# A change to a kernel

A Trainium2 kernel in Tile for eight cores. Each change is traced through the code before it is run; then its result is given, and at the end why.

## The inputs

From the reference program:

~~~python
D_MODEL = 1024
BATCH = 1
SEQ = 512
DEPTH = 1
CHUNK = 64
N_META = 16
PAD_FRONT = (-N_META) % CHUNK
CONV_DIM = D_MODEL
CONV_WIDTH = 31
M_HEADS = 4
M_DV = D_MODEL // M_HEADS
M_DK = M_DV // 2
M_DIM = M_HEADS * M_DV
QK_SCALE = M_DK ** -0.5
N_EXPERTS = 32
TOP_K = 4
D_FF = D_MODEL
SWIGLU_ALPHA = 1.702
SWIGLU_LIMIT = 7.0
MOE_BLOCK = 128
NORM_EPS = 1e-5
NEG_GATE = -1.0e4
GLU_OFF = 0
Q_OFF = GLU_OFF + 2 * CONV_DIM
K_OFF = Q_OFF + M_HEADS * M_DK
V_OFF = K_OFF + M_HEADS * M_DK
I_OFF = V_OFF + M_DIM
F_OFF = I_OFF + M_HEADS
O_OFF = F_OFF + M_HEADS
GC_OFF = O_OFF + M_DIM
GM_OFF = GC_OFF + D_MODEL
N_IN = GM_OFF + D_MODEL
kernel_name = 'hybrid_conformer_mlstm_moe_block'
_drawn_inputs = setup_float32
def setup_float32(seed: int = 0) -> dict:
    key = jax.random.key(0)
    ks = jax.random.split(key, 24)
    D = D_MODEL
    nrm = jax.random.normal
    b_in = 0.02 * nrm(ks[4], (DEPTH, N_IN), jnp.float32)
    b_in = b_in.at[:, F_OFF:O_OFF].add(jnp.linspace(3.0, 6.0, M_HEADS))
    return {
        'x': nrm(ks[0], (BATCH, SEQ, D), jnp.float32),
        'meta_tokens': nrm(ks[1], (N_META, D), jnp.float32),
        'norm_mix_g': 1.0 + 0.02 * nrm(ks[2], (DEPTH, D), jnp.float32),
        'w_in': nrm(ks[3], (DEPTH, D, N_IN), jnp.float32) * D ** -0.5,
        'b_in': b_in,
        'conv_dw_w': nrm(ks[5], (DEPTH, CONV_WIDTH, CONV_DIM), jnp.float32) * CONV_WIDTH ** -0.5,
        'conv_dw_b': 0.02 * nrm(ks[6], (DEPTH, CONV_DIM), jnp.float32),
        'conv_ln_g': 1.0 + 0.02 * nrm(ks[7], (DEPTH, CONV_DIM), jnp.float32),
        'conv_ln_b': 0.02 * nrm(ks[8], (DEPTH, CONV_DIM), jnp.float32),
        'conv_pw_w': nrm(ks[9], (DEPTH, CONV_DIM, D), jnp.float32) * CONV_DIM ** -0.5,
        'conv_pw_b': 0.02 * nrm(ks[10], (DEPTH, D), jnp.float32),
        'mlstm_norm_g': 1.0 + 0.02 * nrm(ks[11], (DEPTH, M_DIM), jnp.float32),
        'mlstm_out_w': nrm(ks[12], (DEPTH, M_DIM, D), jnp.float32) * M_DIM ** -0.5,
        'w_out': nrm(ks[13], (DEPTH, D, D), jnp.float32) * D ** -0.5,
        'norm_ffn_g': 1.0 + 0.02 * nrm(ks[14], (DEPTH, D), jnp.float32),
        'router_w': nrm(ks[15], (DEPTH, D, N_EXPERTS), jnp.float32) * D ** -0.5,
        'router_b': 0.01 * nrm(ks[16], (DEPTH, N_EXPERTS), jnp.float32),
        'expert_w1': nrm(ks[17], (DEPTH, N_EXPERTS, D, 2 * D_FF), jnp.float32) * D ** -0.5,
        'expert_b1': 0.02 * nrm(ks[18], (DEPTH, N_EXPERTS, 2 * D_FF), jnp.float32),
        'expert_w2': nrm(ks[19], (DEPTH, N_EXPERTS, D_FF, D), jnp.float32) * D_FF ** -0.5,
        'expert_b2': 0.02 * nrm(ks[20], (DEPTH, N_EXPERTS, D), jnp.float32),
        'final_norm_g': 1.0 + 0.02 * nrm(ks[21], (D,), jnp.float32),
    }
def setup_float32(seed=0):
    import zlib
    import numpy as np
    out = dict(_drawn_inputs(seed))
    spreads = {}
    factors = {'expert_b1': 5.495, 'expert_b2': 6.268, 'final_norm_g': 2.746}
    for name, (base, spread) in spreads.items():
        noise = np.random.default_rng([zlib.crc32(name.encode()), seed]).standard_normal(out[name].shape)
        drawn = base * np.exp(spread * noise) if base else spread * noise
        out[name] = jnp.asarray(drawn.astype(out[name].dtype))
    for name, factor in factors.items():
        out[name] = (out[name] * factor).astype(out[name].dtype)
    return out
def setup_inputs():
    return {k: jnp.asarray(v).astype(jnp.bfloat16) for k, v in setup_float32(0).items()}
~~~

## The kernel

This version passes the check below. Parts that the changes do not touch are left out, as marked.

~~~python
import concourse.bass as bass
from concourse import mybir
import concourse.tile as tile
BF = mybir.dt.bfloat16
F32 = mybir.dt.float32
ACT = mybir.ActivationFunctionType
ALU = mybir.AluOpType
AX = ("core_a", "core_b", "hbm")
G8 = [list(range(8))]
D = 1024
# ... lines 11 to 17 stand in the diff
    return {
        "conv_dw_w": (None, None, AX),
        "conv_dw_b": (None, AX),
        "conv_ln_g": (None, AX),
        "conv_ln_b": (None, AX),
        "conv_pw_w": (None, None, AX),
        "conv_pw_b": (None, AX),
        "mlstm_norm_g": (None, AX),
        "mlstm_out_w": (None, None, AX),
        "w_out": (None, None, AX),
        "router_w": (None, AX, None),
        "expert_w1": (None, AX, None, None),
        "expert_b1": (None, AX, None),
        "expert_w2": (None, AX, None, None),
        "expert_b2": (None, AX, None),
    }
def kernel(tc, ins, outs):
    nc = tc.nc
    V, S, P, PE = nc.vector, nc.scalar, nc.gpsimd, nc.tensor
    out = outs[0]
# ... lines 38 to 43 stand in the diff
        wp = st.enter_context(tc.sbuf_pool(name="wp", bufs=1))
        fst = ExitStack()
        fr_ = fst.enter_context(tc.sbuf_pool(name="fr", bufs=1))
        tmp = fst.enter_context(tc.sbuf_pool(name="tmp", bufs=1))
        psA = st.enter_context(tc.psum_pool(name="psA", bufs=2))
        psB = st.enter_context(tc.psum_pool(name="psB", bufs=4))
        def z2(name="z2"):
            return psA.tile([128, 2, 512], F32, name=name, tag="z2")
        def bank(name="bk", dt=F32, shape=None):
# ... lines 53 to 126 stand in the diff
                tc.add_manual_dep(ins_.ins, prev[-2].ins.name,
                                  mybir.DependencyInfo(mybir.DependencyClass.Sync, mybir.DependencyReason.DATA),
# ... lines 129 to 145 stand in the diff
        onesb = cst.tile([128, 128], BF, name="onesb")
        V.memset(onesf[:], 1.0)
        V.memset(onesb[:], 1.0)
        P.affine_select(out=identf[:], in_=onesf[:], pattern=[[-1, 128]], compare_op=ALU.is_equal, fill=0.0,
                        base=0, channel_multiplier=1)
        V.tensor_copy(ident[:], identf[:])
        trif = cst.tile([128, 128], F32, name="trif")
        P.affine_select(out=trif[:], in_=onesf[:], pattern=[[1, 128]], compare_op=ALU.is_ge, fill=0.0,
                        base=0, channel_multiplier=-1)
        tris = cst.tile([128, 128], BF, name="tris")
        P.affine_select(out=tris[:], in_=onesb[:], pattern=[[1, 128]], compare_op=ALU.is_gt, fill=0.0,
# ... lines 157 to 159 left out
        big = cst.tile([128, 128], F32, name="big")
        P.affine_select(out=big[:], in_=zf[:], pattern=[[1, 128]], compare_op=ALU.is_ge, fill=1e30,
                        base=0, channel_multiplier=-1)
        pair = cst.tile([128, 64, 2], F32, name="pair")
        P.affine_select(out=pair[:], in_=onesf[:].rearrange("p (a b) -> p a b", b=2), pattern=[[-2, 64], [0, 2]],
                        compare_op=ALU.is_ge, fill=0.0, base=0, channel_multiplier=1)
        P.affine_select(out=pair[:], in_=pair[:], pattern=[[2, 64], [0, 2]],
                        compare_op=ALU.is_ge, fill=0.0, base=1, channel_multiplier=-1)
        iot = cst.tile([128, C], BF, name="iot")
        P.iota(iot[:], pattern=[[1, C]], base=0, channel_multiplier=0, allow_small_or_imprecise_dtypes=True)
        mhalf = cst.tile([128, 4], F32, name="mhalf")
        V.memset(mhalf[:], -0.5)
        o256 = cst.tile([128, 128], BF, name="o256")
# ... lines 173 to 198 stand in the diff
            ms = tmp.tile([128, 1], F32, name="ms", bufs=2)
# ... lines 200 to 211 stand in the diff
                for k in range(8):
                    PE.matmul(z[:, hh, 0:264], lhsT=w[:, k], rhs=uT[:, k, hh * 264:(hh + 1) * 264],
                              start=(k == 0), stop=(k == 7))
            return z[:, :, 0:264]
        def zx(w):
            z = bank("zx")
# ... lines 218 to 242 stand in the diff
        tot = cst.tile([128, 5], F32, name="tot")
        V.tensor_copy(tot[:], fps[:, 8:13])
        incl = cst.tile([128, 5], F32, name="incl")
        V.tensor_tensor_scan(incl[:], onesf[:, 0:5], tot[:], 0.0, op0=ALU.mult, op1=ALU.add)
        Fc = cst.tile([128, 5], F32, name="Fc")
        V.tensor_copy(Fc[:, 0:1], fps[:, 0:1])
        V.tensor_tensor(Fc[:, 1:5], fps[:, 1:5], incl[:, 0:4], op=ALU.add)
        ac = cst.tile([128, 5], F32, name="ac")
        V.tensor_tensor(ac[:], gif[:, :, 0], Fc[:], op=ALU.subtract)
        abc = z2("abc")
        fbc = bank("fbc")
        acb = tmp.tile([128, 5, 128], F32, name="acb", tag="bcb", bufs=2)
        fcb = tmp.tile([128, 5, 128], F32, name="fcb", tag="bcb", bufs=2)
        V.tensor_copy(acb[:], ac[:].unsqueeze(2).broadcast_to([128, 5, 128]))
# ... lines 257 to 270 stand in the diff
        flo = fr_.tile([128, TX], F32, name="flo", tag="t_gm")
        V.scalar_tensor_tensor(flo[:], fbc[:], -1.0, Mx, op0=ALU.mult, op1=ALU.subtract)
# ... lines 273 to 368 stand in the diff
        stv = sts[:].rearrange("p (b t) -> p b t", t=2)
        mu = cst.tile([128, 4], F32, name="mu")
        V.tensor_scalar(mu[:], stv[:, :, 0], 1.0 / D, None, op0=ALU.mult)
        var = cst.tile([128, 4], F32, name="var")
        V.tensor_tensor(var[:], mu[:], mu[:], op=ALU.mult)
        V.scalar_tensor_tensor(var[:], stv[:, :, 1], 1.0 / D, var[:], op0=ALU.mult, op1=ALU.subtract)
        V.tensor_scalar(var[:], var[:], 0.0, EPS, op0=ALU.max, op1=ALU.add)
        rl = cst.tile([128, 4], F32, name="rl")
        P.tensor_tensor(rl[:], var[:], mhalf[:, 0:4], op=ALU.pow)
        V.tensor_tensor(mu[:], mu[:], rl[:], op=ALU.mult)
        mub = tmp.tile([128, 4, 128], F32, name="mub", tag="f", bufs=3)
        rlb = tmp.tile([128, 4, 128], F32, name="rlb", tag="f", bufs=3)
        V.tensor_copy(mub[:], mu[:].unsqueeze(2).broadcast_to([128, 4, 128]))
        V.tensor_copy(rlb[:], rl[:].unsqueeze(2).broadcast_to([128, 4, 128]))
        mups, rlps = bank("mups"), bank("rlps")
        for b in range(4):
            PE.matmul(mups[:, b * 128:(b + 1) * 128], lhsT=mub[:, b], rhs=identf[:], start=True, stop=True)
            PE.matmul(rlps[:, b * 128:(b + 1) * 128], lhsT=rlb[:, b], rhs=identf[:], start=True, stop=True)
        V.tensor_tensor(c32[:], c32[:], rlps[:], op=ALU.mult)
        V.tensor_tensor(c32[:], c32[:], mups[:], op=ALU.subtract)
        th = tmp.tile([128, TX], F32, name="th", tag="f", bufs=3)
        S.activation(th[:], c32[:], ACT.Tanh, scale=HLNG, bias=HLNB)
        V.tensor_scalar(c32[:], c32[:], col(R_LNG), col(R_LNB), op0=ALU.mult, op1=ALU.add)
        yc = fr_.tile([128, TX], BF, name="yc", tag="t_cb")
        V.scalar_tensor_tensor(yc[:], th[:], 1.0, c32[:], op0=ALU.add, op1=ALU.mult)
        ycg = cst.tile([128, 8, TX], BF, name="ycg", tag="slC")
        allgather(ycg[:], yc[:], "R p f -> S p R f", "s2")
        cv = bank("cv")
        for k in range(8):
            PE.matmul(cv[:], lhsT=wpw[:, k], rhs=ycg[:, k], start=(k == 0), stop=(k == 7))
        mc = fr_.tile([128, TX], F32, name="mc", tag="t_og")
        V.tensor_scalar(mc[:], cv[:], 0.5, col(R_PWB), op0=ALU.mult, op1=ALU.add)
        V.tensor_tensor(mc[:], mc[:], sgc[:], op=ALU.mult)
        ml = bank("ml")
        for k in range(8):
            PE.matmul(ml[:], lhsT=wow[:, k], rhs=hmg[:, k], start=(k == 0), stop=(k == 7))
        t2 = tmp.tile([128, TX], F32, name="t2", tag="f", bufs=3)
        V.tensor_tensor(t2[:], ml[:], sgm[:], op=ALU.mult)
        mx = fr_.tile([128, TX], BF, name="mx", tag="t_mx")
        V.tensor_tensor(mx[:], t2[:], mc[:], op=ALU.add)
        mg = cst.tile([128, 8, TX], BF, name="mg", tag="slB")
        allgather(mg[:], mx[:], "R p f -> S p R f", "s3")
        V.tensor_scalar(rwg[:], rw[:], 0.0, None, op0=ALU.add)
        fcol = cst.tile([128, 1], F32, name="fcol")
        V.tensor_copy(fcol[:], colsf[:, bass.ds(pidv + R_FG, 1)])
        V.tensor_scalar(rwg[:], rwg[:], fcol[:], None, op0=ALU.mult)
        hp = bank("hp")
        for b in range(4):
            for k in range(8):
                PE.matmul(hp[:, b * 128:(b + 1) * 128], lhsT=mg[:, k, b::4], rhs=wot[:, k], start=(k == 0), stop=(k == 7))
        h32 = cst.tile([128, 4, 128], F32, name="h32")
        V.tensor_tensor(h32[:], hp[:].rearrange("p (b c) -> p b c", b=4), xs[:], op=ALU.add)
        hb = cst.tile([128, 4, 128], BF, name="hb")
        S.copy(hb[:], h32[:])
        hg = cst.tile([128, 8, 4, 128], BF, name="hg", tag="slC")
# ... lines 424 to 433 left out
        lg = bank("lg")
        for b in range(4):
            PE.matmul(lg[:, b * 32:(b + 1) * 32], lhsT=hTs[:, b], rhs=rwg[:], start=True, stop=True)
        V.tensor_copy(lp[:, :, 0:32], lg[:, 0:128].rearrange("p (b e) -> p b e", b=4))
        lr = cst.tile([128, 8, 132], F32, name="lr")
        allgather(lr[:], lp[:].rearrange("p b e -> p (b e)"), "R p f -> S p R f", "s5")
        fst.close()
        mo = st.enter_context(tc.sbuf_pool(name="mo", bufs=1, reuse_waits="tile"))
        mt = st.enter_context(tc.sbuf_pool(name="mt", bufs=2, reuse_waits="tile"))
        hres = mo.tile([128, 4, D], BF, name="hres")
        P.memset(hres[:], 0.0)
        V.tensor_copy(hres[:, :, bass.ds(pidv * 128, 128)], hb[:])
        ls = cst.tile([128, 4, 33], F32, name="ls")
        V.tensor_reduce(ls[:].rearrange("p b e -> p (b e)"), lr[:].rearrange("p r f -> p f r"),
                        axis=mybir.AxisListType.X, op=ALU.add)
        rst = cst.tile([128, 4], F32, name="rst")
        V.tensor_scalar(rst[:], ls[:, :, 32], 1.0 / D, EPS, op0=ALU.mult, op1=ALU.add)
        P.tensor_tensor(rst[:], rst[:], mhalf[:, 0:4], op=ALU.pow)
        lo_ = cst.tile([128, 4, 32], F32, name="lo_")
        V.tensor_tensor(lo_[:], ls[:, :, 0:32], rst[:].unsqueeze(2).broadcast_to([128, 4, 32]), op=ALU.mult)
        V.tensor_tensor(lo_[:], lo_[:], rb[:].unsqueeze(1).broadcast_to([128, 4, 32]), op=ALU.add)
# ... lines 455 to 458 left out
        V.tensor_tensor(mk[:], lo_[:], mx8[:, :, 3:4].broadcast_to([128, 4, 32]), op=ALU.is_ge)
        ex = cst.tile([128, 4, 32], F32, name="ex")
        V.tensor_tensor(ex[:], lo_[:], mx8[:, :, 0:1].broadcast_to([128, 4, 32]), op=ALU.subtract)
        S.activation(ex[:], ex[:], ACT.Exp)
        V.tensor_tensor(ex[:], ex[:], mk[:], op=ALU.mult)
        den = cst.tile([128, 4], F32, name="den")
        V.tensor_reduce(den[:], ex[:], axis=mybir.AxisListType.X, op=ALU.add)
        V.reciprocal(den[:], den[:])
        mkl = cst.tile([128, 4, 4], BF, name="mkl")
        V.tensor_copy(mkl[:], mk[:, :, bass.ds(pidv * 4, 4)])
        gl = cst.tile([128, 4, 4], F32, name="gl")
        V.tensor_tensor(gl[:], ex[:, :, bass.ds(pidv * 4, 4)], den[:].unsqueeze(2).broadcast_to([128, 4, 4]), op=ALU.mult)
        pp = bank("pp")
        PE.matmul(pp[:, 0:16], lhsT=tris[:], rhs=mkl[:].rearrange("p b e -> p (b e)"), start=True, stop=True)
        PE.matmul(pp[:, 16:32], lhsT=onesb[:], rhs=mkl[:].rearrange("p b e -> p (b e)"), start=True, stop=True)
        bt = cst.tile([128, 5, 4], F32, name="bt")
        V.memset(bt[:, 0], 0.0)
        for b in range(4):
            V.tensor_tensor(bt[:, b + 1], bt[:, b], pp[:, 16 + 4 * b:20 + 4 * b], op=ALU.add)
        pos = cst.tile([128, 4, 4], F32, name="pos")
        V.tensor_tensor(pos[:], pp[:, 0:16].rearrange("p (b e) -> p b e", b=4), bt[:, 0:4], op=ALU.add)
        V.scalar_tensor_tensor(pos[:], pos[:], 1.0, mkl[:], op0=ALU.add, op1=ALU.mult)
        V.tensor_scalar(pos[:], pos[:], -1.0, None, op0=ALU.add)
        Sm = mo.tile([128, 4, 4, C], BF, name="Sm")
        Gm = mo.tile([128, 4, 4, C], BF, name="Gm")
        for e in range(4):
            for b in range(4):
                V.tensor_scalar(Sm[:, b, e], iot[:], pos[:, b, e:e + 1], rst[:, b:b + 1], op0=ALU.is_equal, op1=ALU.mult)
# ... lines 487 to 494 stand in the diff
            for b in range(4):
                PE.matmul(xp[:], lhsT=hg[:, k, b], rhs=Sm[:, b].rearrange("p e c -> p (e c)"), start=(b == 0), stop=(b == 3))
            if k % 2:
                S.mul(X[:, k].rearrange("p e c -> p (e c)"), xp[:], col(R_FG + k))
# ... lines 499 to 525 stand in the diff
                V.scalar_tensor_tensor(actT[:, g * 4:(g + 1) * 4], ll[:], 1.0, gg[:], op0=ALU.add, op1=ALU.mult)
            for dh in range(2):
                yp_ = bank("yp_")
# ... lines 529 to 564 stand in the diff
~~~

## The check

Each version is built for the chip and then run in the instruction-level simulator with its race detector on. The run must end, and the outputs must be finite and agree with the reference within bounds. A version can fail by a data race, a semaphore race, a deadlock, NaN or inf, wrong values, a read of memory that it has not written, or a refusal by the build. The simulator fills memory that was never written with NaN and refuses most reads of bytes that still belong to an earlier tile. Tile gives a tile its slot at its first write; tiles of one tag take their slots in the order in which the code first writes them, while other ready work may be reordered; a deadlock over slots is found when the kernel is built. The race detector takes semaphore waits and drains, with what follows from them, as order. Queue order serves between TensorE's matmuls and transposes, except in the row-tile case below; on another engine it does not order a compute instruction's write after an earlier compute instruction's read, whatever the distance. It also counts as data races, when nothing orders them, two engines on one PSUM bank and 32-partition quadrant, reads included; two matmuls from different row tiles of one tiling mode into one bank and quadrant; and two Pool instructions in which different Q7 cores both read or both write the same 16 partitions, the cores being counted from each operand's start partition. A wait on an engine's compute instruction covers its earlier compute instructions. Most reads of SBUF or PSUM bytes last written under another tensor's name are refused, padding included.

## Change 1, to the kernel above

~~~diff
--- before.py
+++ after.py
@@ -11,7 +11,8 @@
 T = 528
 TX = 512
 EPS = 1e-5
-C = 128
+C = 112
+NCH = 24
 Q_OFF, K_OFF, V_OFF, I_OFF = 2048, 2560, 3072, 4096
 F_OFF, O_OFF, GC_OFF, GM_OFF = 4100, 4104, 5128, 6152
 def input_shard_spec():
@@ -38,6 +39,8 @@
     pid = nc.sync.partition_id()
     head = nc.sync.snap(pid // 2)
     pidv = nc.vector.partition_id()
+    headv = nc.vector.snap(pidv // 2)
+    subv = nc.vector.snap(pidv % 2)
     from contextlib import ExitStack
     with ExitStack() as st:
         cst = st.enter_context(tc.sbuf_pool(name="cst", bufs=1))
@@ -53,74 +56,66 @@
             return psB.tile(shape or [128, 512], dt, name=name, tag="b")
         hx = fr_.tile([128, 5, D], BF, name="hx", tag="hx")
         x0 = ins["x"][0]
-        nc.sync.dma_start(out=hx[0:16, 0], in_=ins["meta_tokens"][:, :])
-        nc.sync.dma_start(out=hx[16:128, 0], in_=x0[0:112])
-        nc.scalar.dma_start(out=hx[:, 1:3], in_=x0[112:368].rearrange("(b p) d -> p b d", p=128))
-        nc.sync.dma_start(out=hx[:, 3], in_=x0[368:496])
-        nc.scalar.dma_start(out=hx[0:16, 4], in_=x0[496:512])
+        xb = x0.rearrange("(b p) d -> p b d", p=128)
+        nc.sync.dma_start(out=hx[:, 1], in_=xb[:, 0])
+        nc.scalar.dma_start(out=hx[:, 2], in_=xb[:, 1])
+        nc.sync.dma_start(out=hx[:, 3:5], in_=xb[:, 2:4])
+        nc.scalar.dma_start(out=hx[0:16, 0], in_=ins["meta_tokens"][:, :])
         gmix = fr_.tile([128, D], BF, name="gmix", tag="t_gm")
-        nc.sync.dma_start(out=gmix[:], in_=ins["norm_mix_g"][0:1, :].broadcast_to([128, D]))
+        nc.scalar.dma_start(out=gmix[:], in_=ins["norm_mix_g"][0:1, :].broadcast_to([128, D]))
         w_in = ins["w_in"][0].rearrange("(k p) c -> p k c", p=128)
+        b_in = ins["b_in"]
         def wcols(name, off, n=128):
             t = fr_.tile([128, 8, n], BF, name=name)
             nc.sync.dma_start(out=t[:], in_=w_in[:, :, bass.ds(off, n)])
             return t
-        wif = cst.tile([128, 8, 2], BF, name="wif")
-        nc.sync.dma_start(out=wif[:, :, 0:1], in_=w_in[:, :, bass.ds(head + I_OFF, 1)])
-        nc.sync.dma_start(out=wif[:, :, 1:2], in_=w_in[:, :, bass.ds(head + F_OFF, 1)])
+        NR = 100
+        rows = cst.tile([NR, 128], BF, name="rows")
+        (R_DW, R_DWB, R_LNG, R_LNB, R_PWB, R_MNG, R_FG, R_B1, R_B2) = (0, 31, 32, 33, 34, 35, 36, 44, 76)
+        nc.sync.dma_start(out=rows[0:31], in_=ins["conv_dw_w"][0])
+        nc.sync.dma_start(out=rows[R_B1:R_B1 + 32], in_=b_in[0, 0:4096].rearrange("(r c) -> r c", c=128))
+        nc.sync.dma_start(out=rows[R_B2:R_B2 + 24], in_=b_in[0, O_OFF:O_OFF + 3072].rearrange("(r c) -> r c", c=128))
+        wg = wcols("wg", pid * 128 + 1024)
+        wa = wcols("wa", pid * 128)
+        for r, nm in ((R_DWB, "conv_dw_b"), (R_LNG, "conv_ln_g"), (R_LNB, "conv_ln_b"),
+                      (R_PWB, "conv_pw_b"), (R_MNG, "mlstm_norm_g")):
+            nc.sync.dma_start(out=rows[r:r + 1], in_=ins[nm][:, :])
+        nc.sync.dma_start(out=rows[R_FG:R_FG + 8], in_=ins["norm_ffn_g"][0].rearrange("(k p) -> k p", p=128))
+        wif = cst.tile([128, 8, 8], BF, name="wif")
+        nc.sync.dma_start(out=wif[:], in_=w_in[:, :, I_OFF:I_OFF + 8])
+        bif = cst.tile([128, 8], BF, name="bif")
+        nc.sync.dma_start(out=bif[:], in_=b_in[0:1, I_OFF:I_OFF + 8].broadcast_to([128, 8]))
         wk = wcols("wk", head * 128 + K_OFF)
         wq = wcols("wq", head * 128 + Q_OFF)
-        wv = fr_.tile([128, 8, 256], BF, name="wv")
-        nc.sync.dma_start(out=wv[:, :, 0:128], in_=w_in[:, :, bass.ds(pid * 128 + V_OFF, 128)])
-        oth = nc.sync.snap(head * 4 + 1 - pid)
-        nc.sync.dma_start(out=wv[:, :, 128:256], in_=w_in[:, :, bass.ds(oth * 128 + V_OFF, 128)])
-        NR = 64
-        rows = cst.tile([NR, 128], BF, name="rows")
-        b_in = ins["b_in"]
-        (R_DW, R_DWB, R_LNG, R_LNB, R_PWB, R_MNG, R_BA, R_BG, R_BQ, R_BK, R_BO, R_BGC, R_BGM, R_FG) = (
-            0, 31, 32, 33, 34, 35, 36, 37, 38, 39, 40, 41, 42, 43)
-        V.memset(rows[:], 0.0)
-        nc.scalar.dma_start(out=rows[0:31], in_=ins["conv_dw_w"][0])
-        for r, nm in ((R_DWB, "conv_dw_b"), (R_LNG, "conv_ln_g"), (R_LNB, "conv_ln_b"),
-                      (R_PWB, "conv_pw_b"), (R_MNG, "mlstm_norm_g")):
-            nc.scalar.dma_start(out=rows[r:r + 1], in_=ins[nm][:, :])
-        for r, off in ((R_BA, pid * 128), (R_BG, pid * 128 + 1024), (R_BQ, head * 128 + Q_OFF),
-                       (R_BK, head * 128 + K_OFF), (R_BO, pid * 128 + O_OFF),
-                       (R_BGC, pid * 128 + GC_OFF), (R_BGM, pid * 128 + GM_OFF)):
-            nc.sync.dma_start(out=rows[r:r + 1], in_=b_in[:, bass.ds(off, 128)])
-        nc.scalar.dma_start(out=rows[R_FG:R_FG + 8], in_=ins["norm_ffn_g"][0].rearrange("(k p) -> k p", p=128))
-        b1rows = cst.tile([64, 128], BF, name="b1rows")
-        nc.scalar.dma_start(out=b1rows[:], in_=ins["expert_b1"][0].rearrange("e (j p) -> (e j) p", p=128))
-        bif = cst.tile([128, 2], BF, name="bif")
-        nc.sync.dma_start(out=bif[:, 0:1], in_=b_in[0:1, bass.ds(head + I_OFF, 1)].broadcast_to([128, 1]))
-        nc.sync.dma_start(out=bif[:, 1:2], in_=b_in[0:1, bass.ds(head + F_OFF, 1)].broadcast_to([128, 1]))
+        wv = wcols("wv", head * 256 + V_OFF, 256)
         bv = cst.tile([128, 256], BF, name="bv")
-        nc.sync.dma_start(out=bv[:, 0:128], in_=b_in[0:1, bass.ds(pid * 128 + V_OFF, 128)].broadcast_to([128, 128]))
-        nc.sync.dma_start(out=bv[:, 128:256], in_=b_in[0:1, bass.ds(oth * 128 + V_OFF, 128)].broadcast_to([128, 128]))
-        wg = wcols("wg", pid * 128 + 1024)
-        wa = wcols("wa", pid * 128)
+        nc.sync.dma_start(out=bv[:], in_=b_in[0:1, bass.ds(head * 256 + V_OFF, 256)].broadcast_to([128, 256]))
         wo = wcols("wo", pid * 128 + O_OFF)
         wgc = wcols("wgc", pid * 128 + GC_OFF)
         wgm = wcols("wgm", pid * 128 + GM_OFF)
         def wshard(nm):
-            t = fr_.tile([128, 8, 128], BF, name=nm + "_t", tag={"conv_pw_w": "wk", "mlstm_out_w": "wq", "w_out": "wg"}[nm])
+            t = fr_.tile([128, 8, 128], BF, name=nm + "_t")
             nc.sync.dma_start(out=t[:], in_=ins[nm][0].rearrange("(k p) c -> p k c", p=128))
             return t
+        wow = wshard("mlstm_out_w")
         wpw = wshard("conv_pw_w")
-        wow = wshard("mlstm_out_w")
         wot = wshard("w_out")
+        b1rows = cst.tile([64, 128], BF, name="b1rows")
+        nc.sync.dma_start(out=b1rows[:], in_=ins["expert_b1"][0].rearrange("e (j p) -> (e j) p", p=128))
         xs = cst.tile([128, 4, 128], BF, name="xs")
         nc.sync.dma_start(out=xs[:], in_=x0.rearrange("(p b) c -> p b c", b=4)[:, :, bass.ds(pid * 128, 128)])
         rw = cst.tile([128, 32], BF, name="rw")
         nc.sync.dma_start(out=rw[:], in_=ins["router_w"][0])
         rb = cst.tile([128, 32], BF, name="rb")
         nc.sync.dma_start(out=rb[:], in_=ins["router_b"][0:1, :].broadcast_to([128, 32]))
-        fg = cst.tile([128, 512], BF, name="fg")
+        b2s = cst.tile([4, D], BF, name="b2s")
+        nc.sync.dma_start(out=b2s[:], in_=ins["expert_b2"][0])
+        fg = cst.tile([128, 2, 256], BF, name="fg")
+        fgv = ins["final_norm_g"].rearrange("(d c n) -> c d n", d=2, c=2)
         for h in range(2):
-            nc.sync.dma_start(out=fg[h::2, :], in_=ins["final_norm_g"][h * 512:(h + 1) * 512].unsqueeze(0).broadcast_to([64, 512]))
+            nc.sync.dma_start(out=fg[h::2], in_=fgv[h:h + 1].broadcast_to([64, 2, 256]))
         W1 = [[None] * 8 for _ in range(4)]
         W2 = [[None] * 4 for _ in range(4)]
-        B2 = [None] * 4
         prev = []
         def chained(ins_):
             if len(prev) >= 2:
@@ -129,17 +124,18 @@
                                   reason="throttle")
             prev.append(ins_)
         def load_expert(e):
-            for k in range(8):
-                t = wp.tile([128, 2048], BF, name="w1c", tag="w1c", bufs=16)
-                chained(nc.sync.dma_start(out=t[:], in_=ins["expert_w1"][0, e, k * 128:(k + 1) * 128]))
-                W1[e][k] = t
+            w1v = ins["expert_w1"][0, e].rearrange("(k p) c -> p k c", p=128)
+            for q in range(8):
+                c0 = (q % 2) * 1024 + (q // 2) * 256
+                t = wp.tile([128, 8, 256], BF, name="w1c", tag="wc", bufs=NCH)
+                chained(nc.sync.dma_start(out=t[:], in_=w1v[:, :, c0:c0 + 256]))
+                W1[e][q] = t
             for k in range(4):
-                t = wp.tile([128, 2, 1024], BF, name="w2c", tag="w2c", bufs=8)
+                t = wp.tile([128, 2, 1024], BF, name="w2c", tag="wc", bufs=NCH)
                 chained(nc.sync.dma_start(out=t[:], in_=ins["expert_w2"][0, e, k * 256:(k + 1) * 256].rearrange("(k p) c -> p k c", p=128)))
                 W2[e][k] = t
-            t = wp.tile([128, D], BF, name="b2c", tag="b2c", bufs=2)
-            nc.sync.dma_start(out=t[:], in_=ins["expert_b2"][0, e:e + 1, :].broadcast_to([128, D]))
-            B2[e] = t
+        for e in range(4):
+            load_expert(e)
         identf = cst.tile([128, 128], F32, name="identf")
         ident = cst.tile([128, 128], BF, name="ident")
         onesf = cst.tile([128, 128], F32, name="onesf")
@@ -173,26 +169,32 @@
         V.memset(o256[:], 1.0 / 256)
         rT = bank("rT", BF, [128, 1024])
         PE.transpose(rT[:, 0:NR], rows[:], ident[0:NR, 0:NR])
-        PE.transpose(rT[:, 64:128], b1rows[:], ident[0:64, 0:64])
-        colsf = cst.tile([128, 128], F32, name="colsf")
-        V.tensor_copy(colsf[:], rT[:, 0:128])
+        colsf = cst.tile([128, 168], F32, name="colsf")
+        V.tensor_copy(colsf[:, 0:NR], rT[:, 0:NR])
+        rT2 = bank("rT2", BF, [128, 1024])
+        PE.transpose(rT2[:, 0:64], b1rows[:], ident[0:64, 0:64])
+        V.tensor_copy(colsf[:, 100:164], rT2[:, 0:64])
+        XB = 100
         def col(r, n=1):
             return colsf[:, r:r + n]
-        half_ = cst.tile([128, 8], F32, name="half_")
-        for i, r in enumerate((R_BG, R_BO, R_BGC, R_BGM, R_LNG, R_LNB, R_MNG)):
-            V.tensor_scalar(half_[:, i:i + 1], col(r), 0.5, None, op0=ALU.mult)
-        HBG, HBO, HBGC, HBGM, HLNG, HLNB, HMNG = [half_[:, i:i + 1] for i in range(7)]
         QS = 128 ** -0.5
-        bqs = cst.tile([128, 1], F32, name="bqs")
-        V.tensor_scalar(bqs[:], col(R_BQ), QS, None, op0=ALU.mult)
+        dyn = cst.tile([128, 8], F32, name="dyn")
+        DBA, DBG, DBQ, DBK, DBO, DBGC, DBGM = [dyn[:, i:i + 1] for i in range(7)]
+        V.tensor_scalar(DBG, colsf[:, bass.ds(pidv + (R_B1 + 8), 1)], 0.5, None, op0=ALU.mult)
+        V.tensor_copy(DBA, colsf[:, bass.ds(pidv + R_B1, 1)])
+        V.tensor_copy(DBK, colsf[:, bass.ds(headv + (R_B1 + 20), 1)])
+        V.tensor_scalar(DBQ, colsf[:, bass.ds(headv + (R_B1 + 16), 1)], QS, None, op0=ALU.mult)
+        V.tensor_scalar(DBO, colsf[:, bass.ds(pidv + R_B2, 1)], 0.5, None, op0=ALU.mult)
+        V.tensor_scalar(DBGC, colsf[:, bass.ds(pidv + (R_B2 + 8), 1)], 0.5, None, op0=ALU.mult)
+        V.tensor_scalar(DBGM, colsf[:, bass.ds(pidv + (R_B2 + 16), 1)], 0.5, None, op0=ALU.mult)
+        half_ = cst.tile([128, 40], F32, name="half_")
+        V.tensor_scalar(half_[:, 0:36], colsf[:, 0:36], 0.5, None, op0=ALU.mult)
+        HLNG, HLNB, HMNG = [half_[:, i:i + 1] for i in (R_LNG, R_LNB, R_MNG)]
         rwg = cst.tile([128, 32], F32, name="rwg")
-        diag = cst.tile([128, 31, 128], BF, name="diag", tag="slC")
-        for w in range(31):
-            eng = P if w % 3 == 2 else V
-            eng.tensor_scalar(diag[:, w], ident[:], col(w), None, op0=ALU.mult)
         uT = cst.tile([128, 8, T], BF, name="uT", tag="slB")
-        for b in range(5):
-            n = 128 if b < 4 else 16
+        for i, b in enumerate((1, 2, 3, 4, 0)):
+            n = 128 if b else 16
+            c0 = 16 + (b - 1) * 128 if b else 0
             junk = tmp.tile([128, D], BF, name="junk", bufs=1)
             ss = tmp.tile([128, 1], F32, name="ss", bufs=2)
             S.activation(junk[:n], hx[:n, b], ACT.Square, accum_out=ss[:n])
@@ -200,12 +202,16 @@
             P.tensor_scalar(ms[:n], ss[:n], 1.0 / D, EPS, op0=ALU.mult, op1=ALU.add)
             rs = tmp.tile([128, 1], F32, name="rs", bufs=2)
             P.tensor_tensor(rs[:n], ms[:n], mhalf[:n, 0:1], op=ALU.pow)
-            u = tmp.tile([128, D], BF, name="u", bufs=1)
+            u = tmp.tile([128, D], BF, name="u", bufs=2)
             V.scalar_tensor_tensor(u[:n], hx[:n, b], rs[:n], gmix[:n], op0=ALU.mult, op1=ALU.mult)
             tp = bank("tp", BF, [128, 8, 128])
             for k in range(8):
                 PE.transpose(tp[:, k, 0:n], u[:n, k * 128:(k + 1) * 128], ident[:n, :n])
-            (S.copy if b % 2 else V.tensor_copy)(uT[:, :, b * 128:b * 128 + n], tp[:, :, 0:n])
+            (S.copy if i % 2 else V.tensor_copy)(uT[:, :, c0:c0 + n], tp[:, :, 0:n])
+        diag = cst.tile([128, 31, 128], BF, name="diag", tag="slC")
+        for w in range(31):
+            eng = P if w % 3 == 2 else V
+            eng.tensor_scalar(diag[:, w], ident[:], half_[:, w:w + 1], None, op0=ALU.mult)
         def zfull(w):
             z = z2("zf_")
             for hh in range(2):
@@ -218,25 +224,58 @@
             for k in range(8):
                 PE.matmul(z[:], lhsT=w[:, k], rhs=uT[:, k, 16:T], start=(k == 0), stop=(k == 7))
             return z[:]
+        zg = zfull(wg)
+        sg = fr_.tile([128, 2, 264], F32, name="sg", tag="t_sg")
+        S.activation(sg[:], zg, ACT.Tanh, bias=DBG, scale=0.5)
+        V.tensor_scalar(sg[:], sg[:], 1.0, None, op0=ALU.add)
+        za = zfull(wa)
+        yp = fr_.tile([128, 30 + T], BF, name="yp")
+        V.memset(yp[:, 0:30], 0.0)
+        V.scalar_tensor_tensor(yp[:, 30:].rearrange("p (a b) -> p a b", a=2), za, DBA, sg[:],
+                               op0=ALU.add, op1=ALU.mult)
+        cps = bank("cps")
+        for w in range(31):
+            PE.matmul(cps[:], lhsT=diag[:, w], rhs=yp[:, 16 + w:16 + w + TX], start=(w == 0), stop=(w == 30))
+        c32 = fr_.tile([128, TX], F32, name="c32", tag="t_sg")
+        V.tensor_scalar(c32[:], cps[:], col(R_DWB), None, op0=ALU.add)
+        cb = fr_.tile([128, TX], BF, name="cb", tag="t_cb")
+        S.activation(cb[:], cps[:], ACT.Identity, bias=col(R_DWB))
+        csq = fr_.tile([128, TX], BF, name="csq", tag="t_mx")
+        S.activation(csq[:], cps[:], ACT.Square, bias=col(R_DWB))
+        sps = bank("sps")
+        for b in range(4):
+            PE.matmul(sps[:, 2 * b:2 * b + 1], lhsT=cb[:, b * 128:(b + 1) * 128], rhs=onesb[:, 0:1], start=True, stop=True)
+            PE.matmul(sps[:, 2 * b + 1:2 * b + 2], lhsT=csq[:, b * 128:(b + 1) * 128], rhs=onesb[:, 0:1], start=True, stop=True)
+        st_s = cst.tile([128, 8], F32, name="st_s")
+        V.tensor_copy(st_s[:], sps[:, 0:8])
+        st_r = cst.tile([128, 8, 8], F32, name="st_r")
+        def allgather(dst, src, pat, stream):
+            with tc.collective(replica_groups=G8, shared_outs=[dst], sems=1, stream=stream) as cc:
+                inc = cc.remote_dma_broadcast_einops(dst, src, remote_sem=cc.sems[0], repeat=pat)
+                cc.wait_inc(cc.sems[0], inc, acquire=[dst])
+        allgather(st_r[:], st_s[:], "R p f -> S p R f", "s0")
         zif = bank("zif")
         for b in range(5):
-            n = 128 if b < 4 else 16
+            n = 128 if b else 16
+            c0 = 16 + (b - 1) * 128 if b else 0
             for k in range(8):
-                PE.matmul(zif[:n, 2 * b:2 * b + 2], lhsT=uT[:, k, b * 128:b * 128 + n], rhs=wif[:, k],
+                PE.matmul(zif[:n, 8 * b:8 * b + 8], lhsT=uT[:, k, c0:c0 + n], rhs=wif[:, k],
                           start=(k == 0), stop=(k == 7))
+        gif8 = cst.tile([128, 5, 2, 4], F32, name="gif8")
+        V.memset(gif8[:], 0.0)
+        V.tensor_tensor(gif8[:, 1:5].rearrange("p b t h -> p b (t h)"), zif[:, 8:40].rearrange("p (b t) -> p b t", t=8),
+                        bif[:].unsqueeze(1).broadcast_to([128, 4, 8]), op=ALU.add)
+        V.tensor_tensor(gif8[:16, 0].rearrange("p t h -> p (t h)"), zif[:16, 0:8], bif[:16], op=ALU.add)
         gif = cst.tile([128, 5, 2], F32, name="gif")
-        V.memset(gif[:], 0.0)
-        V.tensor_tensor(gif[:, 0:4], zif[:, 0:8].rearrange("p (b t) -> p b t", t=2),
-                        bif[:].unsqueeze(1).broadcast_to([128, 4, 2]), op=ALU.add)
-        V.tensor_tensor(gif[:16, 4], zif[:16, 8:10], bif[:16], op=ALU.add)
+        V.tensor_copy(gif[:], gif8[:, :, :, bass.ds(headv, 1)].rearrange("p b t o -> p b (t o)"))
         fa = cst.tile([128, 5], F32, name="fa")
         V.scalar_tensor_tensor(fa[:], gif[:, :, 1], -1.0, gif[:, :, 1], op0=ALU.mult, op1=ALU.min)
         S.activation(fa[:], fa[:], ACT.Exp)
         S.activation(fa[:], fa[:], ACT.Ln, bias=1.0)
         lf = cst.tile([128, 5], F32, name="lf")
         V.memset(lf[:], 0.0)
-        V.scalar_tensor_tensor(lf[:, 0:4], gif[:, 0:4, 1], 0.0, fa[:, 0:4], op0=ALU.min, op1=ALU.subtract)
-        V.scalar_tensor_tensor(lf[:16, 4:5], gif[:16, 4:5, 1], 0.0, fa[:16, 4:5], op0=ALU.min, op1=ALU.subtract)
+        V.scalar_tensor_tensor(lf[:, 1:5], gif[:, 1:5, 1], 0.0, fa[:, 1:5], op0=ALU.min, op1=ALU.subtract)
+        V.scalar_tensor_tensor(lf[:16, 0:1], gif[:16, 0:1, 1], 0.0, fa[:16, 0:1], op0=ALU.min, op1=ALU.subtract)
         fps = bank("fps")
         PE.matmul(fps[:, 0:5], lhsT=trif[:], rhs=lf[:], start=True, stop=True)
         PE.matmul(fps[:, 8:13], lhsT=onesf[:], rhs=lf[:], start=True, stop=True)
@@ -257,14 +296,10 @@
         V.tensor_copy(fcb[:], Fc[:].unsqueeze(2).broadcast_to([128, 5, 128]))
         abv = abc[:].rearrange("p a b -> p (a b)")
         PE.matmul(abv[:, 496:512], lhsT=acb[:, 0], rhs=identf[:, 0:16], start=True, stop=True)
-        for b in range(5):
-            lo = max(0, b * 128 - 16)
-            hi = min(512, b * 128 + 112)
-            i0 = 16 if b == 0 else 0
-            n = hi - lo
-            nn = i0 + n
-            PE.matmul(abv[:, 512 + lo:512 + hi], lhsT=acb[:nn, b], rhs=identf[:nn, i0:nn], start=True, stop=True)
-            PE.matmul(fbc[:, lo:hi], lhsT=fcb[:nn, b], rhs=identf[:nn, i0:nn], start=True, stop=True)
+        for b in range(1, 5):
+            lo, hi = (b - 1) * 128, b * 128
+            PE.matmul(abv[:, 512 + lo:512 + hi], lhsT=acb[:, b], rhs=identf[:], start=True, stop=True)
+            PE.matmul(fbc[:, lo:hi], lhsT=fcb[:, b], rhs=identf[:], start=True, stop=True)
         Mb = fr_.tile([128, T], F32, name="Mb")
         V.tensor_tensor_scan(Mb[:], onesf[:, 0:1].broadcast_to([128, T]), abv[:, 496:1024], 0.0, op0=ALU.mult, op1=ALU.max)
         Mx = Mb[:, 16:T]
@@ -273,96 +308,71 @@
         S.activation(flo[:], flo[:], ACT.Exp)
         zk = zfull(wk)
         kT = fr_.tile([128, T], BF, name="kT")
-        S.activation(kT[:].rearrange("p (a b) -> p a b", a=2), zk, ACT.Identity, bias=col(R_BK))
+        S.activation(kT[:].rearrange("p (a b) -> p a b", a=2), zk, ACT.Identity, bias=DBK)
         zq = zx(wq)
         qT = fr_.tile([128, TX], BF, name="qT")
-        S.activation(qT[:], zq, ACT.Identity, bias=bqs[:], scale=QS)
+        S.activation(qT[:], zq, ACT.Identity, bias=DBQ, scale=QS)
         vt = fr_.tile([128, 5, 256], BF, name="vt")
         for b in range(5):
-            n = 128 if b < 4 else 16
+            n = 128 if b else 16
+            c0 = 16 + (b - 1) * 128 if b else 0
             zv = bank("zv")
             for k in range(8):
-                PE.matmul(zv[:n, 0:256], lhsT=uT[:, k, b * 128:b * 128 + n], rhs=wv[:, k], start=(k == 0), stop=(k == 7))
+                PE.matmul(zv[:n, 0:256], lhsT=uT[:, k, c0:c0 + n], rhs=wv[:, k], start=(k == 0), stop=(k == 7))
             V.tensor_tensor(vt[:n, b], zv[:n, 0:256], bv[:n], op=ALU.add)
-        zg = zfull(wg)
-        sg = fr_.tile([128, 2, 264], F32, name="sg", tag="t_sg")
-        S.activation(sg[:], zg, ACT.Tanh, bias=HBG, scale=0.5)
-        V.tensor_scalar(sg[:], sg[:], 0.5, 0.5, op0=ALU.mult, op1=ALU.add)
-        za = zfull(wa)
-        yp = fr_.tile([128, 30 + T], BF, name="yp")
-        V.memset(yp[:, 0:30], 0.0)
-        V.scalar_tensor_tensor(yp[:, 30:].rearrange("p (a b) -> p a b", a=2), za, col(R_BA), sg[:],
-                               op0=ALU.add, op1=ALU.mult)
-        cps = bank("cps")
-        for w in range(31):
-            PE.matmul(cps[:], lhsT=diag[:, w], rhs=yp[:, 16 + w:16 + w + TX], start=(w == 0), stop=(w == 30))
-        c32 = fr_.tile([128, TX], F32, name="c32", tag="t_sg")
-        V.tensor_scalar(c32[:], cps[:], col(R_DWB), None, op0=ALU.add)
-        cb = fr_.tile([128, TX], BF, name="cb", tag="t_cb")
-        S.activation(cb[:], cps[:], ACT.Identity, bias=col(R_DWB))
-        csq = fr_.tile([128, TX], BF, name="csq", tag="t_mx")
-        S.activation(csq[:], cps[:], ACT.Square, bias=col(R_DWB))
-        sps = bank("sps")
-        for b in range(4):
-            PE.matmul(sps[:, 2 * b:2 * b + 1], lhsT=cb[:, b * 128:(b + 1) * 128], rhs=onesb[:, 0:1], start=True, stop=True)
-            PE.matmul(sps[:, 2 * b + 1:2 * b + 2], lhsT=csq[:, b * 128:(b + 1) * 128], rhs=onesb[:, 0:1], start=True, stop=True)
-        st_s = cst.tile([128, 8], F32, name="st_s")
-        V.tensor_copy(st_s[:], sps[:, 0:8])
-        st_r = cst.tile([128, 8, 8], F32, name="st_r")
-        def allgather(dst, src, pat, stream):
-            with tc.collective(replica_groups=G8, shared_outs=[dst], sems=1, stream=stream) as cc:
-                inc = cc.remote_dma_broadcast_einops(dst, src, remote_sem=cc.sems[0], repeat=pat)
-                cc.wait_inc(cc.sems[0], inc, acquire=[dst])
-        allgather(st_r[:], st_s[:], "R p f -> S p R f", "s0")
-        No, Nt, dn = bank("No"), bank("Nt"), bank("dn")
+        NN, dn = z2("NN"), bank("dn")
         for b in range(5):
-            n = 128 if b < 4 else 16
-            lo = max(0, b * 128 - 16)
-            dhi = min(512, b * 128 + 112)
-            i0 = 16 if b == 0 else 0
-            sp = z2("sp")
-            PE.matmul(sp[:n, 0, lo:512], lhsT=kT[:, b * 128:b * 128 + n], rhs=qT[:, lo:512], start=True, stop=True)
+            n = 128 if b else 16
+            c0 = 16 + (b - 1) * 128 if b else 0
+            lo = (b - 1) * 128 if b else 0
+            dhi = lo + 128 if b else 0
+            sp = bank("sp")
+            PE.matmul(sp[:n, lo:512], lhsT=kT[:, c0:c0 + n], rhs=qT[:, lo:512], start=True, stop=True)
             wt = tmp.tile([128, TX], F32, name="wt", tag="f", bufs=3)
-            V.tensor_tensor(wt[:n, lo:dhi], Mx[:n, lo:dhi], big[:n, i0:i0 + dhi - lo], op=ALU.add)
-            S.activation(wt[:n, lo:dhi], wt[:n, lo:dhi], ACT.Exp, scale=-1.0, bias=ac[:n, b:b + 1])
+            if b:
+                V.tensor_tensor(wt[:, lo:dhi], Mx[:, lo:dhi], big[:], op=ALU.add)
+                S.activation(wt[:, lo:dhi], wt[:, lo:dhi], ACT.Exp, scale=-1.0, bias=ac[:, b:b + 1])
             if dhi < 512:
                 S.activation(wt[:n, dhi:512], Mx[:n, dhi:512], ACT.Exp, scale=-1.0, bias=ac[:n, b:b + 1])
             pt = tmp.tile([128, TX], BF, name="pt", bufs=2)
-            V.tensor_tensor(pt[:n, lo:512], sp[:n, 0, lo:512], wt[:n, lo:512], op=ALU.mult)
-            PE.matmul(No[:, lo:512], lhsT=vt[:n, b, 0:128], rhs=pt[:n, lo:512], start=(b == 0), stop=(b == 4))
-            PE.matmul(Nt[:, lo:512], lhsT=vt[:n, b, 128:256], rhs=pt[:n, lo:512], start=(b == 0), stop=(b == 4))
+            V.tensor_tensor(pt[:n, lo:512], sp[:n, lo:512], wt[:n, lo:512], op=ALU.mult)
+            for hh in range(2):
+                PE.matmul(NN[:, hh, lo:512], lhsT=vt[:n, b, hh * 128:(hh + 1) * 128], rhs=pt[:n, lo:512], start=(b == 0), stop=(b == 4))
             PE.matmul(dn[:, lo:512], lhsT=onesb[:n, :], rhs=pt[:n, lo:512], start=(b == 0), stop=(b == 4))
-        sqa = tmp.tile([128, TX], BF, name="sqa")
-        S.activation(sqa[:], No[:], ACT.Square)
-        sqb = tmp.tile([128, TX], BF, name="sqb")
-        S.activation(sqb[:], Nt[:], ACT.Square)
+        lnd = cst.tile([128, 1], F32, name="lnd")
+        S.activation(lnd[:], pt[:, 511:512], ACT.Square)
+        S.activation(lnd[:], lnd[:], ACT.Ln, bias=1.0)
+        sqn = tmp.tile([128, 2, TX], BF, name="sqn")
+        S.activation(sqn[:, 0], NN[:, 0], ACT.Square)
+        S.activation(sqn[:, 1], NN[:, 1], ACT.Square)
         df = tmp.tile([128, TX], F32, name="df", tag="f", bufs=3)
         V.scalar_tensor_tensor(df[:], dn[:], -1.0, flo[:], op0=ALU.mult, op1=ALU.max)
         V.tensor_tensor(df[:], df[:], dn[:], op=ALU.max)
-        S.activation(df[:], df[:], ACT.Square, scale=EPS ** 0.5)
+        V.scalar_tensor_tensor(df[:], df[:], EPS, df[:], op0=ALU.mult, op1=ALU.mult)
         ssb = bank("ssb")
-        PE.matmul(ssb[:], lhsT=o256[:], rhs=sqa[:], start=True, stop=False)
-        PE.matmul(ssb[:], lhsT=o256[:], rhs=sqb[:], start=False, stop=True)
+        PE.matmul(ssb[:], lhsT=o256[:], rhs=sqn[:, 0], start=True, stop=False)
+        PE.matmul(ssb[:], lhsT=o256[:], rhs=sqn[:, 1], start=False, stop=True)
         V.tensor_tensor(df[:], df[:], ssb[:], op=ALU.add)
         rn = tmp.tile([128, TX], F32, name="rn", tag="f", bufs=3)
-        P.tensor_tensor(rn[:], df[:], mhalf[:, 0:1].broadcast_to([128, TX]), op=ALU.pow)
+        S.activation(df[:], df[:], ACT.Ln)
+        S.activation(rn[:], df[:], ACT.Exp, scale=-0.5)
         zo = zx(wo)
         og = fr_.tile([128, TX], F32, name="og", tag="t_og")
-        S.activation(og[:], zo, ACT.Tanh, bias=HBO, scale=0.5)
+        S.activation(og[:], zo, ACT.Tanh, bias=DBO, scale=0.5)
         V.tensor_scalar(og[:], og[:], 1.0, HMNG, op0=ALU.add, op1=ALU.mult)
         t1 = tmp.tile([128, TX], F32, name="t1", tag="f", bufs=3)
-        V.tensor_tensor(t1[:], No[:], rn[:], op=ALU.mult)
+        V.tensor_tensor(t1[:], NN[:, bass.ds(subv, 1)].rearrange("p o f -> p (o f)"), rn[:], op=ALU.mult)
         hm = fr_.tile([128, TX], BF, name="hm")
         V.tensor_tensor(hm[:], t1[:], og[:], op=ALU.mult)
         hmg = fr_.tile([128, 8, TX], BF, name="hmg", tag="hx")
         allgather(hmg[:], hm[:], "R p f -> S p R f", "s1")
         zc_ = zx(wgc)
         sgc = fr_.tile([128, TX], F32, name="sgc")
-        S.activation(sgc[:], zc_, ACT.Tanh, bias=HBGC, scale=0.5)
+        S.activation(sgc[:], zc_, ACT.Tanh, bias=DBGC, scale=0.5)
         V.tensor_scalar(sgc[:], sgc[:], 0.5, 0.5, op0=ALU.mult, op1=ALU.add)
         zm_ = zx(wgm)
         sgm = fr_.tile([128, TX], F32, name="sgm")
-        S.activation(sgm[:], zm_, ACT.Tanh, bias=HBGM, scale=0.5)
+        S.activation(sgm[:], zm_, ACT.Tanh, bias=DBGM, scale=0.5)
         V.tensor_scalar(sgm[:], sgm[:], 0.5, 0.5, op0=ALU.mult, op1=ALU.add)
         sts = cst.tile([128, 8], F32, name="sts")
         V.tensor_reduce(sts[:], st_r[:].rearrange("p r f -> p f r"), axis=mybir.AxisListType.X, op=ALU.add)
@@ -487,8 +497,6 @@
         for e in range(4):
             for b in range(4):
                 V.tensor_scalar(Gm[:, b, e], iot[:], pos[:, b, e:e + 1], gl[:, b, e:e + 1], op0=ALU.is_equal, op1=ALU.mult)
-        for e in range(3):
-            load_expert(e)
         X = mo.tile([128, 8, 4, C], BF, name="X")
         for k in range(8):
             xp = bank("xp", F32, [128, 4 * C])
@@ -499,27 +507,36 @@
             else:
                 V.tensor_scalar(X[:, k].rearrange("p e c -> p (e c)"), xp[:], col(R_FG + k), None, op0=ALU.mult)
         Tm = mo.tile([C, 4, 4, 128], BF, name="Tm")
+        for e in range(4):
+            tpp = bank("tpp", BF, [128, 4, 128])
+            for b in range(4):
+                PE.transpose(tpp[:C, b], Gm[:, b, e], ident[:])
+            S.copy(Tm[:, e], tpp[:C])
+        glT = mo.tile([4, 4, 128], BF, name="glT")
+        tpg = bank("tpg")
+        for b in range(4):
+            PE.transpose(tpg[0:4, b * 128:(b + 1) * 128], gl[:, b], identf[:])
+        V.tensor_copy(glT[:], tpg[0:4].rearrange("p (b c) -> p b c", b=4))
         Y = mo.tile([C, 4, D], BF, name="Y")
+        part = mo.tile([128, 2, 4, 512], BF, name="part")
         for e in range(4):
-            if e == 3:
-                load_expert(3)
             actT = mt.tile([128, 8, C], BF, name="actT")
             for g in range(2):
                 hp_ = z2("hp_")
                 for jj in range(4):
                     for lin in range(2):
-                        j = lin * 8 + g * 4 + jj
+                        w = W1[e][(g * 2 + jj // 2) * 2 + lin]
                         for k in range(8):
-                            PE.matmul(hp_[:, lin, jj * C:(jj + 1) * C], lhsT=W1[e][k][:, j * 128:(j + 1) * 128],
+                            PE.matmul(hp_[:, lin, jj * C:(jj + 1) * C], lhsT=w[:, k, (jj % 2) * 128:(jj % 2) * 128 + 128],
                                       rhs=X[:, k, e], start=(k == 0), stop=(k == 7))
                 gg = mt.tile([128, 4, C], F32, name="gg")
                 tt = mt.tile([128, 4, C], F32, name="tt")
                 ll = mt.tile([128, 4, C], BF, name="ll")
                 for jj in range(4):
                     j = g * 4 + jj
-                    V.tensor_scalar(gg[:, jj], hp_[:, 0, jj * C:(jj + 1) * C], col(64 + e * 16 + j), 7.0,
+                    V.tensor_scalar(gg[:, jj], hp_[:, 0, jj * C:(jj + 1) * C], col(XB + e * 16 + j), 7.0,
                                     op0=ALU.add, op1=ALU.min)
-                    S.activation(ll[:, jj], hp_[:, 1, jj * C:(jj + 1) * C], ACT.Identity, bias=col(64 + e * 16 + 8 + j))
+                    S.activation(ll[:, jj], hp_[:, 1, jj * C:(jj + 1) * C], ACT.Identity, bias=col(XB + e * 16 + 8 + j))
                 S.activation(tt[:], gg[:], ACT.Tanh, scale=0.851)
                 V.tensor_scalar(ll[:], ll[:], 7.0, -7.0, op0=ALU.min, op1=ALU.max)
                 V.scalar_tensor_tensor(gg[:], tt[:], 1.0, gg[:], op0=ALU.add, op1=ALU.mult)
@@ -529,36 +546,39 @@
                 for k in range(8):
                     PE.matmul(yp_[:C], lhsT=actT[:, k], rhs=W2[e][k // 2][:, k % 2, dh * 512:(dh + 1) * 512],
                               start=(k == 0), stop=(k == 7))
-                V.scalar_tensor_tensor(Y[:, e, dh * 512:(dh + 1) * 512], yp_[:C], 0.5, B2[e][:C, dh * 512:(dh + 1) * 512],
-                                       op0=ALU.mult, op1=ALU.add)
-            tpp = bank("tpp", BF, [128, 4, 128])
-            for b in range(4):
-                PE.transpose(tpp[:C, b], Gm[:, b, e], ident[:])
-            S.copy(Tm[:, e], tpp[:C])
-        part = mo.tile([128, 4, D], BF, name="part")
-        for b in range(4):
-            for dh in range(2):
-                sc = bank("sc")
-                for e in range(4):
-                    PE.matmul(sc[:], lhsT=Tm[:, e, b], rhs=Y[:, e, dh * 512:(dh + 1) * 512], start=(e == 0), stop=(e == 3))
-                V.tensor_tensor(part[:, b, dh * 512:(dh + 1) * 512], sc[:], hres[:, b, dh * 512:(dh + 1) * 512], op=ALU.add)
-        red = mo.tile([128, 512], BF, name="red")
-        pf = part[:].rearrange("p b d -> p (b d)")
-        with tc.collective(replica_groups=G8, shared_outs=[red[:]], shared_ins=[pf], sems=1, stream="s6") as cc:
-            inc = cc.remote_dma_broadcast_einops(red[:], pf, remote_sem=cc.sems[0], reduce="R (S p) (g n) -> S (p g) n",
-                                                 op=ALU.add, sizes={"g": 8})
-            cc.wait_inc(cc.sems[0], inc, acquire=[red[:]], acquire_for_writing=[pf])
+                S.mul(Y[:, e, dh * 512:(dh + 1) * 512], yp_[:C], 0.5)
+                if e == 3:
+                    for b in range(4):
+                        sc = bank("sc")
+                        PE.matmul(sc[:], lhsT=Tm[:, 3, b], rhs=Y[:, 3, dh * 512:(dh + 1) * 512], start=True, stop=True)
+                        V.tensor_tensor(part[:, dh, b], sc[:], part[:, dh, b], op=ALU.add)
+            if e == 2:
+                for dh in range(2):
+                    for b in range(4):
+                        sc = bank("sc")
+                        for e2 in range(3):
+                            PE.matmul(sc[:], lhsT=Tm[:, e2, b], rhs=Y[:, e2, dh * 512:(dh + 1) * 512], start=(e2 == 0), stop=False)
+                        PE.matmul(sc[:], lhsT=glT[:, b], rhs=b2s[:, dh * 512:(dh + 1) * 512], start=False, stop=True)
+                        V.tensor_tensor(part[:, dh, b], sc[:], hres[:, b, dh * 512:(dh + 1) * 512], op=ALU.add)
+        red = mo.tile([128, 2, 256], BF, name="red")
+        for dh in range(2):
+            pf = part[:, dh].rearrange("p b d -> p (b d)")
+            with tc.collective(replica_groups=G8, shared_outs=[red[:, dh]], shared_ins=[pf], sems=1, stream="s6" + str(dh)) as cc:
+                inc = cc.remote_dma_broadcast_einops(red[:, dh], pf, remote_sem=cc.sems[0], reduce="R (S p) (g n) -> S (p g) n",
+                                                     op=ALU.add, sizes={"g": 8})
+                cc.wait_inc(cc.sems[0], inc, acquire=[red[:, dh]], acquire_for_writing=[pf])
         fss = cst.tile([128, 1], F32, name="fss")
-        fj = mo.tile([128, 512], BF, name="fj")
+        fj = mo.tile([128, 2, 256], BF, name="fj")
         S.activation(fj[:], red[:], ACT.Square, accum_out=fss[:])
         fp = bank("fp")
         PE.matmul(fp[:, 0:1], lhsT=pair[:].rearrange("p a b -> p (a b)"), rhs=fss[:], start=True, stop=True)
         fr = cst.tile([128, 1], F32, name="fr")
         V.tensor_scalar(fr[:], fp[:, 0:1], 1.0 / D, EPS, op0=ALU.mult, op1=ALU.add)
         P.tensor_tensor(fr[:], fr[:], mhalf[:, 0:1], op=ALU.pow)
-        fo = mo.tile([128, 512], BF, name="fo")
+        fo = mo.tile([128, 2, 256], BF, name="fo")
         V.scalar_tensor_tensor(fo[:], red[:], fr[:], fg[:], op0=ALU.mult, op1=ALU.mult)
-        fog = mo.tile([128, 8, 512], BF, name="fog")
-        allgather(fog[:], fo[:], "R p f -> S p R f", "s7")
-        ov = out[0].flatten().rearrange("(s q n) -> q s n", q=128, n=512)
-        nc.sync.dma_start(out=ov, in_=fog[:])
+        fog = mo.tile([128, 8, 2, 256], BF, name="fog", tag="hres")
+        allgather(fog[:].rearrange("p r d n -> p r (d n)"), fo[:].rearrange("p d n -> p (d n)"), "R p f -> S p R f", "s7")
+        ov = out[0].flatten().rearrange("(s t d c n) -> c t s d n", s=8, t=64, d=2, c=2)
+        for c in range(2):
+            (nc.sync if c else nc.scalar).dma_start(out=ov[c], in_=fog[c::2])
~~~

### Trace

1. Hunks in order.
 - `C` 128→112; `NCH` 24 is new.
 - `headv`, `subv` registers are added.
 - Loads: `hx` block 0 is now meta; `rows` has 100 rows with no memset; `wif`/`bif` hold 8 columns; `wv` is one load; `wshard` tiles lose their shared tags; `b2s` is new; `fg` is re-laid.
 - Weights: one tag `wc`, 24 slots, all four experts issued early; tag `b2c` removed.
 - `colsf` 168 columns, `dyn`, `half_`; `diag` moves after `uT`; `u` bufs 1→2.
 - The convolution moves ahead of the gates; `gif8` is new; block order 1..4,0.
 - `No`, `Nt` become `NN` (tag z2); `sp` becomes a bank; `sqn`, `lnd`, Ln/Exp for `rn`.
 - Experts: `Tm` early, `glT`, `part` by halves, two reductions, `fog` under tag `hres`, two output DMAs.

2. Who writes `rows` before `PE.transpose(rT[:, 0:NR], rows[:], ...)` now that the memset is gone? Rows 0–30 come from conv, 31–35 from the five single rows, 36–43 from `R_FG`, 44–75 from `R_B1`, 76–99 from `R_B2`. That is 100 of 100. `colsf` columns 0–99 and 100–163 are written; the largest read is `XB + 3*16 + 15` = 163. Columns 164–167 are never read.

3. Do the dynamic columns pick the right biases? Row 44+pid is a, 52+pid is gate, 60+head is Q, 64+head is K. `O_OFF + 3072` ends at 7176, giving O at 76, GC at 84, GM at 92. These match `DBO`, `DBGC`, `DBGM`. The scale 0.5 dropped from `sg` (now tanh+1) sits in `diag` through `half_[:, w:w+1]`; w reaches 30, inside `half_[:, 0:36]`.

4. Blocks: for b=0, n=16, c0=0; b=1, c0=16; b=4, c0=400, ending at 528. `lf[:16, 0:1]` and `lf[:, 1:5]` are written after a memset, so meta rows 16–127 are zero. The scan runs block 0 first, so the order is right. In attention b=0 has lo=dhi=0, so only the second Exp writes `wt[:16, 0:512]`; b=2 has lo=128, dhi=256; b=4 has lo=384, dhi=512, and the mask covers all of it. `lnd` reads `pt[:, 511:512]` of b=4, all 128 rows written.

5. PSUM slots: does `dn` starve `sp`? `NN` holds one of two z2 slots, `dn` one of four banks, and `sp` rotates through three freed banks. Slots come from a free pool, so no sp needs the slot of `dn`. `NN[:, bass.ds(subv, 1)]` reads head columns sub*128, matching `head*256` plus the core's own half. One PSUM input only, so it is legal for VectorE.

6. `wc` slots: 12 tiles per expert, 24 slots, 48 tiles. Experts 0 and 1 fill them. Expert 2's first load waits for the reader of W1[0][0], which depends on `X` and nothing later on the sync queue except loads already ahead of it. The output DMA follows the last load. No cycle shows in the printed lines.

7. Experts. `q=(g*2+jj//2)*2+lin` selects c0=lin*1024+(q//2)*256; for g=1, jj=3, lin=1, q=7, c0=1792, slice 128:256, so column 1920, j=15. Right. Output columns `jj*C` reach 448, inside one bank. `glT` has K=4 beside K=112 in one group: a small tile and a full tile, not two row tiles of one mode, and TensorE order holds. Bias is weighted by `gl`, as the removed `B2` in `Y` would be by `Gm`.
 Would C=112 drop tokens? The mean load is 64 per expert; 112 is far above, though the real counts cannot be read here.

8. Reduction layout: g=8 over 2048 columns gives n=256; row q=p*8+b*2+c, token (S*16+p)*4+b, column dh*512+c*256+n. `ov` with t=64, d, c, n and `fog[c::2]` agrees; `fg[h::2]` agrees. `fog` takes the slot of `hres`, both 8192 bytes, with `hres` last read at e=2.

9. Space. `cst`, `wp`, `fr` and `tmp` are live together until `fst.close()`. Three untagged `wshard` tiles add 6144, `u` 2048, `b2s` 2048; removing `b2c` saves 4096. Does it still fit? Bytes per partition, padded to 32:
 - `wp`: 24 × 4096 = 98304.
 - `fr`: hx 10240; t_gm 2048; wg, wa, wk, wq 8192; wv 4096; wo, wgc, wgm 6144; three shards 6144; t_sg 2112; yp 1120; t_cb 1024; t_mx 1024; Mb 2112; kT 1056; qT 1024; vt 2560; t_og 2048; hm 1024; sgc, sgm 4096. Sum 56064.
 - `tmp`: junk 2048; ss, ms, rs 192; u 4096; bcb 5120; f 6144; pt 2048; sqn 2048. Sum 21696.
 - `cst`: slB 8448, slC 8192; lr 4224; h32 2048, hb 1024; b2s 2048, fg 1024, xs 1024, bv 512; the constants and small tiles about 9000. With the tiles whose declarations are left out (`zf`, `lp`, `hTs`, `mx8`, about 3232) the sum is about 40768.

10. Total 98304+56064+21696+40768 = 216832. The Trainium skill's SBUF page gives 224 KiB less 16 KiB of descriptor scratch, about 208 KiB = 212992. The excess is about 3840. Without the four unseen declarations it is 213600, still 608 over.

11. Does the same count admit the earlier version? wp 102400, fr 49920, tmp 19648, cst about 38100: about 210070, under 212992. The count agrees with the passing code, so the growth of about 6.8 KB crosses the limit. `C=112` saves only 32 bytes here (`iot`); its larger savings are in `mo` and `mt`, which open later: about 47104+12544 = 59648, below the 77760 they replace.

12. Weighing. Data flow, indices, written bytes and slots all close. The space sum does not: the front phase exceeds the usable SBUF, and the build would meet that before any run. The margin is small, and the exact limit is stated only as approximate, so doubt remains. The forecast is a refusal for lack of space. Should it fit, the riskiest access is `fog` over `hres`, closed by the last `hres` read at e=2.

Verdict before the run: the build refuses it (chance of passing: 36 in 100).

### Result

The version was refused by the build.

~~~text
ValueError: Not enough space for pool "tmp" with 22.1875 kb per partition, max_allocated=0 in MemoryType.SB. There was 17.28125 kb per partition left
Pool allocated at kernel.py:57
~~~

## Why change 1 failed

Another version passed the same check. Against the failing version:

~~~diff
--- before.py
+++ after.py
@@ -12,7 +12,7 @@
 TX = 512
 EPS = 1e-5
 C = 112
-NCH = 24
+NCH = 22
 Q_OFF, K_OFF, V_OFF, I_OFF = 2048, 2560, 3072, 4096
 F_OFF, O_OFF, GC_OFF, GM_OFF = 4100, 4104, 5128, 6152
 def input_shard_spec():
@@ -581,4 +581,5 @@
         allgather(fog[:].rearrange("p r d n -> p r (d n)"), fo[:].rearrange("p d n -> p (d n)"), "R p f -> S p R f", "s7")
         ov = out[0].flatten().rearrange("(s t d c n) -> c t s d n", s=8, t=64, d=2, c=2)
         for c in range(2):
-            (nc.sync if c else nc.scalar).dma_start(out=ov[c], in_=fog[c::2])
+            for d in range(2):
+                (nc.sync if c else nc.scalar).dma_start(out=ov[c][:, :, d], in_=fog[c::2, :, d])
~~~

The rule comes from the message: the build places pools against one per-partition budget, and "tmp" is the one that no longer fits. It wants 22.1875 kb, 22720 bytes, and 17.28125 kb, 17696 bytes, is left, so it is 5024 short.

The causes are added bytes that live at the same time. In `wshard`, dropping the shared `tag={"conv_pw_w": "wk", ...}` adds three 2048-byte tiles to `fr`, 6144. `u` going to `bufs=2` adds 2048 to `tmp`. `b2s` adds 2048 to `cst`, and smaller `cst` tiles (`wif`, `colsf`, `half_`, `gif8` and others) add about 544. Against this, `wp` falls from 16 + 8 chunks of 4096 plus two of 2048, 102400, to 24 × 4096 = 98304. Net growth is about 6688 bytes, so the passing kernel had about 1664 to spare; its shared tags and single `u` protected it.

`NCH = 22` removes two 4096-byte slots, 8192 bytes. `tmp` then has 25888 and needs 22720, with 3168 over. This cures the shortage: the 48 weight chunks rotate through 22 slots, and that version passed the check. Its other hunk splits the output DMAs by `d`; it allocates no tile and so frees no space, and the result does not show whether it was needed.

On a chip. The build refuses this version, so no program exists and nothing reaches a chip.

The trace in hindsight. Steps 9 to 11 decided it. Step 9's `tmp` "Sum 21696" is false: the message says 22720; the printed tiles do give 21696, so 1024 belongs to lines not printed. Step 9's list of tiles whose declarations are left out, `zf`, `lp`, `hTs`, `mx8`, omits `mk`, which is also declared in left-out lines. Step 10's "The excess is about 3840" is false: 22720 − 17696 = 5024. The `wp` 98304 and `fr` 56064 recount correctly, as do the `mo` and `mt` sums. Step 11's "tmp 19648" for the earlier version is false in the same way: 22720 less the 2048 of `u` is 20672. The `cst` total rested partly on a guess, "about 9000". The result settles that the pools do not fit; the message gives the space left for `tmp`, not the exact limit. Step 5's free-pool claim about `sp` and `dn` is not tested by this refusal; the repair, with the same `sp` and `dn` lines, passed.

To carry over. When a change splits shared tags or adds buffers in pools that are open together, add up bytes per partition for all of them at the point where the last opens, and treat a sum near the limit with unseen tiles as likely too large.
